# Transformer layer with sparse attention, gated recurrence and routed experts

A Trainium2 kernel in raw Bass, and a series of changes to it. Each change is traced through the code, then its result is given.

The kernel gives each engine one instruction stream and orders the streams with counting semaphores. `sync` fills a four-slot weight ring and later the expert weights, `tensor` multiplies into eight PSUM banks, `scalar` and `vector` move and transform the results, and `gpsimd` gathers token rows by index. The tail first runs a shared expert over four token tiles, then loops over `n_steps` routed passes of up to 128 tokens, unrolled by four: gather, transpose, gate and up, transpose, down, store. Expert outputs pass through two `yb_` buffers into `y_d`, from which eight rows per token are gathered, weighted, added to `acc` and normalised. Buffers are reused in turn, and each semaphore threshold says which earlier reader or writer must have finished.

## The inputs

The reference program's inputs, by name, type and shape:

~~~text
x: float32 [1, 512, 1024]
c: float32 [1, 1024]
w_ada: float32 [1, 1024, 6144]
b_ada: float32 [1, 6144]
w_in: float32 [1, 1024, 3272]
kv_norm_g: float32 [1, 128]
w_uk: float32 [1, 8, 64, 128]
w_uv: float32 [1, 8, 128, 64]
rel_bias: float32 [32, 8]
hgrn_lb: float32 [1, 512]
gnorm_g: float32 [1, 128]
w_out: float32 [1, 1024, 1024]
ln1_g: float32 [1, 1024]
ln1_b: float32 [1, 1024]
w_router: float32 [1, 1024, 64]
router_bias: float32 [1, 64]
w_gate: float32 [1, 64, 1024, 256]
w_up: float32 [1, 64, 1024, 256]
w_down: float32 [1, 64, 256, 1024]
ws_gate: float32 [1, 1024, 256]
ws_up: float32 [1, 1024, 256]
ws_down: float32 [1, 256, 1024]
ln2_g: float32 [1, 1024]
ln2_b: float32 [1, 1024]
~~~

## The kernel

This version passes the check below. Parts that the changes do not touch are left out, as marked.

~~~python
from contextlib import ExitStack
import concourse.bass as bass
import numpy as np
from concourse import mybir
F32 = mybir.dt.float32
BF16 = mybir.dt.bfloat16
I32 = mybir.dt.int32
ALU = mybir.AluOpType
ACT = mybir.ActivationFunctionType
AX_X = mybir.AxisListType.X
P = 128
T, D = 512, 1024
NT = T // P
KD = D // P
HA, DA, R = 8, 64, 128
TOPK = 128
HB, DK = 4, 128
NE, ED, NG, TG, EK = 64, 256, 8, 4, 8
KF = ED // P
ALPHA = 2.0 ** 0.25
ATTN_SCALE = DA ** -0.5
IDX_SCALE = (8 ** -0.5) * (64 ** -0.5)
ROUTED_SCALE = 2.5
NEG = -1.0e30
FILL = -3.0e38
TAKEN = -3.4e38
RING = 4
W = 512
NBIAS = 640
LEVELS = [64, 32, 16, 8, 4, 2, 1]
MAXPASS = NT
UNROLL = 4
OOB = 4096
def level_masks():
    s, t = np.arange(P)[:, None], np.arange(P)[None, :]
    out = [(s // (2 * m) == t // (2 * m)) & (s % (2 * m) < m) & (t % (2 * m) >= m) for m in LEVELS]
    return np.stack(out + [s == t], 1).astype(np.uint8).reshape(P, -1)
def bucket_onehot():
    starts = [8, 12, 16, 23, 32, 46, 64, 91]
    out = np.zeros((32, NBIAS), np.float32)
    for m in range(NBIAS):
        rel = m - (T - 1)
        n = abs(rel)
        b = n if n < 8 else 7 + sum(n >= x for x in starts)
        out[b + (16 if rel > 0 else 0), m] = 1.0
    return out
def build(nc, x, c, w_ada, b_ada, w_in, kv_norm_g, w_uk, w_uv, rel_bias, hgrn_lb, gnorm_g, w_out,
# ... lines 48 to 56 left out
    vbias_d = nc.dram_tensor("bias_by_position", (HA, P, NBIAS), F32).ap()
    u2_d = nc.dram_tensor("u2_rows", (T, D), F32).ap()
    y_d = nc.dram_tensor("expert_rows", (T * EK + P, D), F32).ap()
    with ExitStack() as ctx:
        def sb(name, shape, dt=F32, at=ctx):
            return at.enter_context(nc.sbuf_tensor(name, shape, dt))
        def sem(name):
            return ctx.enter_context(nc.semaphore(name))
        ps = [ctx.enter_context(nc.psum_tensor(f"ps{i}", [P, 512], F32)) for i in range(8)]
# ... lines 66 to 121 left out
        PT = big1[:].rearrange("p a (h n) -> p a h n", n=P)
# ... lines 123 to 125 left out
        wx = sb("wx", [P, UNROLL, 6, D])
        acc = sb("acc", [P, NT, D])
        xg = sb("xg", [P, 2, D])
        xT = sb("xT", [P, 2, KD, P])
        yb_ = sb("yrow", [P, 2, D])
        hs = sb("hs", [P, 2, ED])
        hT = sb("hT", [P, 2, KF, P])
        sel1 = sb("sel1", [P, 2, NT, P], BF16)
        gates = sb("gates", [P, NT, NE])
        akey = sb("akey", [P, NT, NE])
        posr = sb("posr", [P, NT, MAXPASS * NE + 8])
        idxf = sb("idxf", [P, 2])
        idx = sb("idx", [P, 4], I32)
        slot8 = sb("slot8", [P, NT, EK])
        slot8i = sb("slot8i", [P, NT * EK], I32)
        gate8 = sb("gate8", [P, NT * EK])
        rt = sb("rt", [P, 6, NT * NE])
        grp = sb("grp", [P, NT * 8 * 12])
        maskb = sb("maskb", [P, NT, NE], BF16)
        nit = sb("nit", [1, 2], I32)
        u2T = wx[:, 1, 0:4, :].rearrange("p a (b n) -> p (a b) n", n=T)
        const_ready = sem("const_ready")
        small_loaded = sem("small_loaded")
        x_loaded = sem("x_loaded")
        ring_full = [sem(f"ring_full{i}") for i in range(RING)]
        ada_used = sem("ada_used")
        z_used = sem("z_used")
        acc_ready = sem("acc_ready")
        cols_summed = sem("cols_summed")
        cols_ready = sem("cols_ready")
        xt_done = sem("xt_done")
        ut_ready = sem("ut_ready")
        z_done = sem("z_done")
        z_evac = sem("z_evac")
        rel_done = sem("rel_done")
        rel_relu = sem("rel_relu")
        rel_used = sem("rel_used")
# ... lines 163 to 222 left out
            def __init__(self, eng, own):
                self.eng, self.own, self.n = eng, own, 0
            def __call__(self, ins):
                ins.then_inc(self.own, 1)
                self.n += 1
            def wait(self):
                self.eng.wait_ge(self.own, self.n)
# ... lines 230 to 241 left out
        def unit_full(eng, n):
            eng.wait_ge(ring_full[n % RING], full_at[n])
        def unit_free(eng, n):
            eng.wait_ge(ada_used if units[n][0] == "ada" else z_used, used_before[n])
        zs = list(range(17 + 12))
        block_cols = [0, 128, 384, 768]
        NSMALL = 13
        NSTEP = NT * HA + 4
        r_read = sem("r_read")
        u2_ready = sem("u2_ready")
        def layernorm(dve, step, r, dst, t, done):
            step(dve.scalar_tensor_tensor(out=r, in0=dst, scalar=ALPHA, in1=r, op0=ALU.mult, op1=ALU.add))
            step.wait()
# ... lines 255 to 266 left out
            step.wait()
            dve.tensor_tensor(dst, r, lnrow[:, 1, :], ALU.add).then_inc(done, 1)
        shared_loaded = sem("shared_loaded")
        rout_done = sem("rout_done")
# ... lines 271 to 306 left out
        VIRT = NT
        def slot_weights(s):
            w = wx[:, s, :, :].rearrange("p a n -> p (a n)")
            return (w[:, 0:2048].rearrange("p (j n) -> p j n", j=KD), w[:, 2048:4096].rearrange("p (j n) -> p j n", j=KD),
                    w[:, 4096:6144].rearrange("p (j n) -> p j n", j=KF))
        def flat_weights(s):
            w = wx[:, s, :, :].rearrange("p a n -> p (a n)")
            return w[:, 0:2048], w[:, 2048:4096], w[:, 4096:6144]
        def steps(eng):
            eng.wait_ge(route_ready, 1)
            return eng.value_load(nit[0:1, 0:1], min_val=NE, max_val=MAXPASS * NE)
        def sync_tail(sp):
# ... lines 319 to 322 left out
            def load(s, e):
                for dst, src in zip(flat_weights(s), (wg_v, wu_v, wd_v)):
                    sp.dma_start(dst, src[e] if isinstance(e, int) else src[bass.ds(e, 1)].rearrange("o p n -> (o p) n"))\
                        .then_inc(w_full[s], 16)
            load(0, 0)
            for t in range(NT):
# ... lines 329 to 334 left out
            load(3, 3)
            sp.wait_ge(y2_done, VIRT)
            load(1, 1)
            load(2, 2)
            n_steps = steps(sp)
            def store(u, row, waits, stored):
                sp.wait_ge(y_stored, stored)
                sp.wait_ge(y2_act, waits)
                sp.wait_ge(y2_dve, waits)
                sp.dma_start(y_d[bass.ds(row, P), :], yb_[:, u % 2, :]).then_inc(y_stored, 16)
            def first_row(col):
                return sp.value_load(base_i[0:1, bass.ds(col, 1)], min_val=0, max_val=T * EK)
            n16 = sp.snap(n_steps * 16)
            with sp.Fori(0, n_steps - UNROLL, UNROLL) as i:
                i16 = sp.snap(i * 16)
                for u in range(UNROLL):
                    done = sp.snap(i + (VIRT + u + 1))
                    stored = sp.snap(i16 + (u + 4) * 16)
                    row = first_row(i + u)
                    e = sp.snap((i + (UNROLL + u)) % NE)
                    sp.wait_ge(y2_done, done)
                    load(u, e)
                    store(u, row, done, stored)
            for u in range(UNROLL):
                done = sp.snap(n_steps + (VIRT + u + 1 - UNROLL))
                row = first_row(n_steps + (u - UNROLL))
                stored = n16 + u * 16
                done = sp.snap(sp.to_reg(done), min_val=1, max_val=1024)
                store(u, row, done, stored)
            for t in range(NT):
                sp.wait_ge(row_out, t + 1)
                sp.dma_start(out_t[:, t, :], x1[:, t, :]).then_inc(out_stored, 16)
            sp.wait_ge(out_stored, 16 * NT)
        def pool_tail(pool):
            for t in range(NT):
                pool.wait_ge(x1_ready, t + 1)
                if t >= 2:
                    pool.wait_ge(u2t_done, 2 * (t - 1))
                    pool.wait_ge(u2_stored[t % 2], 16)
                pool.tensor_tensor(u2[:, t % 2, :], x1[:, t, :], mods[:, 2, :], ALU.mult).then_inc(u2_half, 1)
                pool.wait_ge(u2_half, t + 1)
                pool.tensor_tensor(u2[:, t % 2, :], u2[:, t % 2, :], mods[:, 1, :], ALU.add).then_inc(u2_ready, 1)
            pool.wait_ge(u2t_done, 2 * NT)
            pool.memset(tri8[:], 1.0).then_inc(tri8_ready, 1)
            pool.wait_ge(tri8_ready, 1)
            v = tri8[:].rearrange("p (a b) -> p a b", b=NG)
            pool.affine_select(out=v, in_=v, compare_op=ALU.is_gt, fill=0.0, base=0, pattern=[[1, NG], [-1, NG]],
                               channel_multiplier=0).then_inc(tri8_ready, 1)
            pool.memset(xg[:, 0, :], 0.0).then_inc(xg_zero, 1)
            pool.memset(xg[:, 1, :], 0.0).then_inc(xg_zero, 1)
            pool.memset(posr[:, :, MAXPASS * NE:], -1.0e6).then_inc(xg_zero, 1)
            pool.memset(yb_[:, 0, 0:1], 0.0).then_inc(y_stored, 32)
            pool.memset(yb_[:, 1, 0:1], 0.0).then_inc(y_stored, 32)
            for t in range(2):
                pool.wait_ge(u2_stored[t], 32)
            pool.wait_ge(xg_zero, 3)
            def gather(col, buf, bound=T - 1):
                pool.indirect_dma_start(out=xg[:, buf, :], out_offset=None, in_=u2_d[:, :],
                                        in_offset=bass.IndirectOffsetOnAxis(ap=idx[:, col:col + 1], axis=0),
                                        bounds_check=bound, oob_is_err=False).then_inc(gathered[buf], 16)
            for k in range(2):
                pool.wait_ge(idx_ready, k + 1)
                gather(k, k)
            n_steps = steps(pool)
            last, zero = pool.alloc_register("last_row"), pool.alloc_register("row_zero")
            pool.reg_mov(zero, 0)
            with pool.Fori(0, n_steps, UNROLL) as i:
                for u in range(UNROLL):
                    pool.wait_ge(idx_ready, i + (u + 3))
                    pool.reg_add(last, zero, T - 1)
                    gather((u + 2) % 4, u % 2, last)
            pool.wait_ge(y_stored, 16 * n_steps + 64)
            for b_ in range(2):
                pool.wait_ge(gathered[b_], 8 * n_steps + 16)
            for s in range(UNROLL):
                pool.wait_ge(w_full[s], 12 * n_steps)
            pool.reg_add(last, zero, T * EK - 1)
            for t in range(NT):
                if t >= 2:
                    pool.wait_ge(yg_used, t - 1)
                for k in range(EK):
                    pool.indirect_dma_start(out=yg[t % 2][:, k, :], out_offset=None, in_=y_d[0:T * EK, :],
                                            in_offset=bass.IndirectOffsetOnAxis(ap=slot8i[:, t * EK + k:t * EK + k + 1], axis=0),
                                            bounds_check=last, oob_is_err=False).then_inc(yg_loaded[t % 2], 16)
        def act_tail(act):
            act.wait_ge(rout_done, 1)
            act.activation(rt[:, 0, :], ps[6][:, 0:NT * NE], ACT.Exp, scale=-1.0).then_inc(rout_exp, 1)
            def silu_gate(n, u):
                act.wait_ge(gu_done, n + 1)
                if not isinstance(n, int) or n >= 2:
                    act.wait_ge(ht_done, n - 1)
                act.activation(hs[:, u % 2, :], ps[u % 2][:, 0:ED], ACT.Silu).then_inc(silu_ready, 1)
            def turned(n, u):
                act.wait_ge(ht_done, n + 1)
                if not isinstance(n, int) or n >= 2:
                    act.wait_ge(y2_done, n - 1)
                act.activation(hT[:, u % 2, :, :], ps[4][:, 0:ED].rearrange("p (j n) -> p j n", n=P),
                               ACT.Copy).then_inc(ht_ready, 1)
            def rows_half(col_wait):
                act.wait_ge(xt2_done, col_wait)
            for t in range(NT):
                silu_gate(t, t)
                turned(t, t)
                act.wait_ge(y2_done, t + 1)
                act.wait_ge(u2_stored[0], 32)
                act.wait_ge(u2_stored[1], 32)
                act.activation(acc[:, t, 0:512], ps[6][:], ACT.Copy).then_inc(y2_act, 1)
            act.wait_ge(xt2_done, 1)
            act.activation(xT[:, 0, 0:4, :], ps[2][:].rearrange("p (j n) -> p j n", n=P), ACT.Copy).then_inc(xt2_act, 1)
            n_steps = steps(act)
            with act.Fori(0, n_steps, UNROLL) as i:
                for u in range(UNROLL):
                    silu_gate(i + (VIRT + u), u)
                    act.wait_ge(xt2_done, i + (u + 2))
                    act.activation(xT[:, (u + 1) % 2, 0:4, :], ps[2][:].rearrange("p (j n) -> p j n", n=P),
                                   ACT.Copy).then_inc(xt2_act, 1)
                    turned(i + (VIRT + u), u)
                    act.wait_ge(y2_done, i + (VIRT + u + 1))
                    act.wait_ge(y_stored, 16 * i + (16 * u + 48))
                    act.activation(yb_[:, u % 2, 0:512], ps[6][:], ACT.Copy).then_inc(y2_act, 1)
            for t in range(NT):
                act.wait_ge(r_ready, NT + t + 1)
                act.activation(stat[:, 33:34], stat[:, 32:33], ACT.Sqrt).then_inc(r_std, 1)
        def pe_tail(pe):
            pe.wait_ge(u2t_ready, 2 * NT)
            for t in range(NT):
                for j in range(KD):
                    mm = pe.matmul(ps[6][:, t * NE:(t + 1) * NE], u2T[:, j, t * P:(t + 1) * P], wr[:, j, :],
                                   start=(j == 0), stop=(j == KD - 1))
            mm.then_inc(rout_done, 1)
            def gate_up(n, u, s, lhs):
                if not isinstance(n, int) or n >= 2:
                    pe.wait_ge(h_ready, n - 1)
                for k, w in enumerate(slot_weights(s)[0:2]):
                    for j in range(KD):
                        mm = pe.matmul(ps[u % 2][:, k * ED:(k + 1) * ED], lhs(j), w[:, j, :],
                                       start=(j == 0), stop=(j == KD - 1))
                mm.then_inc(gu_done, 1)
            def turn_h(n, u):
                pe.wait_ge(h_ready, n + 1)
                if not isinstance(n, int) or n >= 1:
                    pe.wait_ge(ht_ready, n)
                for j in range(KF):
                    mm = pe.transpose(ps[4][:, j * P:(j + 1) * P], hs[:, u % 2, j::KF], ident[:])
                mm.then_inc(ht_done, 1)
            def down(n, u, s):
                pe.wait_ge(ht_ready, n + 1)
                if not isinstance(n, int) or n >= 1:
                    pe.wait_ge(y2_act, n)
                    pe.wait_ge(y2_dve, n)
                w = slot_weights(s)[2]
                for half in range(2):
                    for j in range(KF):
                        mm = pe.matmul(ps[6 + half][:], hT[:, u % 2, j, :], w[:, j, half * 512:half * 512 + 512],
                                       start=(j == 0), stop=(j == KF - 1))
                mm.then_inc(y2_done, 1)
            def places():
                pe.wait_ge(mask_ready, 1)
                for t in range(NT):
                    for q in range(t):
                        pe.matmul(ps[2][:, t * NE:(t + 1) * NE], onesb[:], maskb[:, q, :], start=(q == 0), stop=False)
                    pe.matmul(ps[2][:, t * NE:(t + 1) * NE], trib[:], maskb[:, t, :], start=(t == 0), stop=True)
                for t in range(NT):
                    mm = pe.matmul(ps[3][:, 0:NE], onesb[:], maskb[:, t, :], start=(t == 0), stop=(t == NT - 1))
                mm.then_inc(pos_done, 1)
            pe.wait_ge(shared_loaded, 48)
            pe.wait_ge(rout_exp, 1)
            for t in range(NT):
                gate_up(t, t, 2, lambda j: u2T[:, j, t * P:(t + 1) * P])
                if t == 3:
                    places()
                turn_h(t, t)
                down(t, t, 2)
            def tokens_of(n, k):
                pe.wait_ge(hot_ready, n + 1)
                if not isinstance(n, int) or n >= 1:
                    pe.wait_ge(idx_ready, n)
                for t in range(NT):
                    pe.matmul(ps[5][:, 0:1], sel1[:, k % 2, t, :], tok_hi[:, t:t + 1], start=(t == 0), stop=False)
                    mm = pe.matmul(ps[5][:, 0:1], sel1[:, k % 2, t, :], tok_lo[:], start=False, stop=(t == NT - 1))
                mm.then_inc(idx_done, 1)
            def turn_rows(buf):
                for k in range(2):
                    for j in range(4):
                        mm = pe.transpose(ps[2 + k][:, j * P:(j + 1) * P], xg[:, buf, 4 * k + j::KD], ident[:])
                mm.then_inc(xt2_done, 1)
            tokens_of(0, 0)
            tokens_of(1, 1)
            pe.wait_ge(gathered[0], 16)
            turn_rows(0)
            n_steps = steps(pe)
            with pe.Fori(0, n_steps, UNROLL) as i:
                for u in range(UNROLL):
                    pe.wait_ge(w_full[u], 12 * i + 48)
                    pe.wait_ge(xt2_act, i + (u + 1))
                    pe.wait_ge(xt2_dve, i + (u + 1))
                    gate_up(i + (VIRT + u), u, u, lambda j: xT[:, u % 2, j, :])
                    pe.wait_ge(gathered[(u + 1) % 2], 8 * i + 16 * ((u + 1) // 2 + 1))
                    turn_rows((u + 1) % 2)
                    turn_h(i + (VIRT + u), u)
                    tokens_of(i + (u + 2), u)
                    down(i + (VIRT + u), u, u)
        def dve_tail(dve, step):
            sc, sel, gs, m_, tmp, tmp2 = (rt[:, k, :] for k in range(6))
            G = NT * NG
            def seq(ins):
                step(ins)
                step.wait()
            dve.wait_ge(rout_exp, 1)
            dve.wait_ge(tri8_ready, 2)
            seq(dve.tensor_scalar(sc, sc, 1.0, None, ALU.add))
            seq(dve.reciprocal(sc, sc))
            seq(dve.tensor_tensor(sel.rearrange("p (t e) -> p t e", e=NE), sc.rearrange("p (t e) -> p t e", e=NE),
                                  rbias[:].unsqueeze(1).broadcast_to([P, NT, NE]), ALU.add))
# ... lines 549 to 554 left out
            this = g4.unsqueeze(3).broadcast_to([P, NT, NG, NG])
            sq = lambda a: a.rearrange("p (t g h) -> p t g h", g=NG, h=NG)
            step(dve.tensor_tensor(sq(tmp), other, this, ALU.is_gt))
            seq(dve.tensor_tensor(sq(tmp2), other, this, ALU.is_equal))
# ... lines 559 to 615 left out
            def output_slots():
                for t in range(NT):
                    seq(dve.max(slot8[:, t, :], akey[:, t, :]))
                    seq(dve.tensor_scalar(slot8i[:, t * EK:(t + 1) * EK], slot8[:, t, :], -1.0, None, ALU.add))
                    hit = rt[:, 4:6, :].rearrange("p a n -> p (a n)").rearrange("p (k e) -> p k e", e=NE)
                    seq(dve.tensor_tensor(hit, akey[:, t, :].unsqueeze(1).broadcast_to([P, EK, NE]),
                                          slot8[:, t, :].unsqueeze(2).broadcast_to([P, EK, NE]), ALU.is_equal))
                    seq(dve.tensor_tensor(hit, hit, gates[:, t, :].unsqueeze(1).broadcast_to([P, EK, NE]), ALU.mult))
                    seq(dve.tensor_reduce(gate8[:, t * EK:(t + 1) * EK], hit, AX_X, ALU.add))
            def gate_times_up(n, u):
                dve.wait_ge(silu_ready, n + 1)
                dve.tensor_tensor(hs[:, u % 2, :], hs[:, u % 2, :], ps[u % 2][:, ED:2 * ED], ALU.mult).then_inc(h_ready, 1)
            for t in range(NT):
                gate_times_up(t, t)
                if t == 3:
                    places()
                dve.wait_ge(y2_done, t + 1)
                dve.wait_ge(u2_stored[0], 32)
                dve.wait_ge(u2_stored[1], 32)
                dve.tensor_copy(acc[:, t, 512:1024], ps[7][:]).then_inc(y2_dve, 1)
            output_slots()
            def one_hots(n, col, k):
                if not isinstance(n, int) or n >= 2:
                    dve.wait_ge(idx_done, n - 1)
                dve.tensor_tensor(sel1[:, k % 2, :, :], slot_row[:].unsqueeze(1).broadcast_to([P, NT, P]),
                                  col.broadcast_to([P, NT, P]), ALU.is_equal).then_inc(hot_ready, 1)
            def indices(n, k):
                dve.wait_ge(idx_done, n + 1)
                dve.tensor_scalar(idx[:, k % 4:k % 4 + 1], ps[5][:, 0:1], float(OOB), None, ALU.add).then_inc(idx_ready, 1)
            for k in range(2):
                one_hots(k, posr[:, :, k:k + 1], k)
                indices(k, k)
            dve.wait_ge(xt2_done, 1)
            dve.tensor_copy(xT[:, 0, 4:8, :], ps[3][:].rearrange("p (j n) -> p j n", n=P)).then_inc(xt2_dve, 1)
            n_steps = steps(dve)
            with dve.Fori(0, n_steps, UNROLL) as i:
                for u in range(UNROLL):
                    gate_times_up(i + (VIRT + u), u)
                    one_hots(i + (u + 2), posr[:, :, bass.ds(i + (u + 2), 1)], u)
                    dve.wait_ge(xt2_done, i + (u + 2))
                    dve.tensor_copy(xT[:, (u + 1) % 2, 4:8, :],
                                    ps[3][:].rearrange("p (j n) -> p j n", n=P)).then_inc(xt2_dve, 1)
                    indices(i + (u + 2), u + 2)
                    dve.wait_ge(y2_done, i + (VIRT + u + 1))
                    dve.wait_ge(y_stored, 16 * i + (16 * u + 48))
                    dve.tensor_copy(yb_[:, u % 2, 512:1024], ps[7][:]).then_inc(y2_dve, 1)
            dve.wait_ge(ln_loaded, 64)
            for t in range(NT):
                dve.wait_ge(yg_loaded[t % 2], 16 * EK * (t // 2 + 1))
                for k in range(EK):
                    ins = dve.scalar_tensor_tensor(out=acc[:, t, :], in0=yg[t % 2][:, k, :],
                                                   scalar=gate8[:, t * EK + k:t * EK + k + 1], in1=acc[:, t, :],
                                                   op0=ALU.mult, op1=ALU.add)
                    if k < EK - 1:
                        seq(ins)
                    else:
                        ins.then_inc(yg_used, 1)
                dve.wait_ge(yg_used, t + 1)
                seq(dve.tensor_tensor(acc[:, t, :], acc[:, t, :], mods[:, 3, :], ALU.mult))
                layernorm(dve, step, acc[:, t, :], x1[:, t, :], NT + t, row_out)
        block = ctx.enter_context(nc.Block())
        @block.sync
        def _(sp):
            sp.dma_start(xin[:], x_t).then_inc(x_loaded, 16)
            for n, (kind, parts) in enumerate(units):
                if n >= RING:
                    unit_free(sp, n - RING)
                src = {"ada": ada_v, "z": win_v, "out": wout_v}[kind]
                for at, col, w in parts:
                    sp.dma_start(ring[:, n % RING, :, at:at + w], src[:, :, col:col + w]).then_inc(ring_full[n % RING], 16)
                if n == ADA1 - 1:
                    sp.wait_ge(vb_ready, 1)
                    sp.dma_start(vbias_d, vb.unsqueeze(1).broadcast_to([HA, P, NBIAS])).then_inc(vb_stored, 16)
            sync_tail(sp)
        @block.gpsimd
        def _(pool):
            step = Steps(pool, p_seq)
            step(pool.memset(ident[:], 0.0))
            step(pool.memset(onesb[:], 1.0))
            pool.memset(ones[:], 1.0).then_inc(const_ready, 1)
            step.wait()
            pool.affine_select(out=ident[:], in_=ident[:], compare_op=ALU.not_equal, fill=1.0, base=0,
                               pattern=[[-1, P]], channel_multiplier=1).then_inc(const_ready, 1)
            pool.affine_select(out=trib[:], in_=onesb[:], compare_op=ALU.is_gt, fill=0.0, base=0,
                               pattern=[[1, P]], channel_multiplier=-1).then_inc(const_ready, 1)
            pool.wait_ge(const_ready, 2)
            pool.tensor_copy(identb[:], ident[:]).then_inc(const_ready, 1)
            pool.iota(slot_row[:], pattern=[[1, P]], base=0, channel_multiplier=0,
                      allow_small_or_imprecise_dtypes=True).then_inc(const_ready, 1)
            pool.iota(tok_hi[:], pattern=[[P, NT]], base=-OOB, channel_multiplier=0,
                      allow_small_or_imprecise_dtypes=True).then_inc(const_ready, 1)
            pool.iota(tok_lo[:], pattern=[[0, 1]], base=0, channel_multiplier=1,
                      allow_small_or_imprecise_dtypes=True).then_inc(const_ready, 1)
            pool.wait_ge(rel_done, 24)
            pool.memset(at_, 0.0).then_inc(at_zero, 1)
            pool_tail(pool)
        NCONST = 7
        @block.scalar
        def _(act):
            step = Steps(act, a_seq)
            def small_load(dst, src):
                act.dma_start(dst, src).then_inc(small_loaded, 16)
            small_load(ccol[:, 0, :], c[0].rearrange("(p j) -> p j", j=KD))
            small_load(bcol[:], b_ada[0, 0:2 * D].rearrange("(m p j) -> p m j", m=2, j=KD))
            small_load(kvg[:], kv_norm_g[0:1, :].broadcast_to([P, R]))
            small_load(gng[:], gnorm_g[0:1, :].broadcast_to([P, DK]))
            small_load(relb[:], rel_bias)
            small_load(onehot, onehot_d)
            small_load(wuk[:], w_uk[0].rearrange("(m a) e r -> (a e) m r", a=2))
            small_load(wuv[:], w_uv[0].rearrange("h r e -> r h e"))
            small_load(rbias[:], router_bias[0:1, :].broadcast_to([P, NE]))
            small_load(wr[:], w_router[0].rearrange("(p j) e -> p j e", j=KD))
            small_load(lmask[:].rearrange("p a n -> p (a n)"), masks_d)
            act.wait_ge(small_loaded, 16 * 11)
            act.activation(ccol[:, 1, :], ccol[:, 0, :], ACT.Silu).then_inc(cols_ready, 1)
            act.wait_ge(cols_ready, 3)
            for j in range(KD):
                act.wait_ge(xt_done, j + 1)
                act.activation(uT[:, j, :], ps[j % 4][:], ACT.Identity, scale=mcol[:, 1, j:j + 1],
                               bias=mcol[:, 0, j:j + 1]).then_inc(ut_ready, 1)
            zc = [0]
            def evac(dst, func=ACT.Identity, src=None, scale=1.0):
                n = zc[0]
                act.wait_ge(z_done, n + 1)
                act.activation(dst, ps[n % 4][:] if src is None else src(ps[n % 4]), func, scale=scale).then_inc(z_evac, 1)
                zc[0] += 1
            for m in range(4):
                evac(iqT[:, m, :])
            evac(ikT[:])
            for t in range(NT):
                act.wait_ge(z_done, zc[0] + 1)
                act.activation(iw[:, t, :], ps[zc[0] % 4][:, 0:8], ACT.Copy, scale=IDX_SCALE)
                evac(ckv[:, t, :], src=lambda b: b[:, 8:8 + R])
            n = 0
            for b in (3, 2, 1):
# ... lines 751 to 768 left out
            act.activation(vb[:, 0:512], ps[6][0:HA, :], ACT.Copy)
            act.activation(vb[:, 512:NBIAS], ps[7][0:HA, 0:128], ACT.Copy).then_inc(vb_ready, 1)
            act.wait_ge(ckv_var, 1)
            act.activation(small[:, 8:12], small[:, 4:8], ACT.Sqrt).then_inc(ckv_std, 1)
            act.wait_ge(ct_done, 1)
            act.activation(cT[:], ps[4][:], ACT.Copy).then_inc(ct_ready, 1)
            act.wait_ge(lf_dve, 1)
            act.wait_ge(z_evac, zc[0])
# ... lines 777 to 792 left out
            for c_ in range(NT - 1):
                act.wait_ge(ket_done, c_ + 1)
                act.activation(ke_tok[:, c_, :], ps[c_][:], ACT.Copy).then_inc(ket_ready, 1)
            for c_ in range(NT):
                act.wait_ge(o_done, c_ + 1)
# ... lines 798 to 803 left out
                act.activation(ybT[:, :, c_ * P:(c_ + 1) * P], ps[c_ % 2][:].rearrange("p (h n) -> p h n", n=P),
                               ACT.Copy).then_inc(ybt_ready, 1)
            act.wait_ge(vb_stored, 16)
            act.dma_start(biasT, bass.AP(tensor=vbias_d.tensor, offset=vbias_d.offset + P - 1,
                                         ap=[[NBIAS - 1, P], [P * NBIAS, HA], [1, 512]])).then_inc(bias_loaded, 16)
            for m in range(4):
                act.dma_start(mods[:, m, :], b_ada[0:1, (2 + m) * D:(3 + m) * D].broadcast_to([P, D])).then_inc(brow_loaded, 16)
            act.dma_start(x1, x_t).then_inc(xre_loaded, 16)
            for h in range(HA):
                act.wait_ge(ql_done, h + 1)
                act.activation(q_lat[:, h, :], ps[h % 4][:], ACT.Copy, scale=ATTN_SCALE).then_inc(ql_ready, 1)
            act.wait_ge(ql_done, HA)
            act.dma_start(lnrow[:, 0, :], ln1_g[0:1, :].broadcast_to([P, D])).then_inc(ln_loaded, 16)
            act.dma_start(lnrow[:, 1, :], ln1_b[0:1, :].broadcast_to([P, D])).then_inc(ln_loaded, 16)
            for s in range(NSTEP):
# ... lines 819 to 828 left out
                if 0 <= s - 1 < NT * HA:
# ... lines 830 to 834 left out
                    act.activation(PT[:, 0:b + 1, h, :],
                                   ps[2 + n % 2][:, 0:P * (b + 1)].rearrange("p (k n) -> p k n", n=P),
                                   ACT.Copy).then_inc(pt_ready, 1)
                if s >= 2 and (s - 2) % 4 == 3 and s - 2 < NT * HA:
                    g = (s - 2) // 4
                    act.wait_ge(ot_done, g + 1)
                    if g >= 2:
                        act.wait_ge(y_done, g - 1)
                    act.activation(oT[:, g % 2, :], ps[4 + g % 2][:], ACT.Copy).then_inc(ot_ready, 1)
                if s >= 4 and (s - 4) % 8 == 7 and s - 4 < NT * HA:
                    b = (s - 4) // 8
                    act.wait_ge(yat_done, b + 1)
                    act.activation(yaT[:, :, b * P:(b + 1) * P], ps[7][:].rearrange("p (k n) -> p k n", n=P),
                                   ACT.Copy).then_inc(yat_ready, 1)
            for t in range(NT):
                act.wait_ge(r_ready, t + 1)
                act.activation(stat[:, 33:34], stat[:, 32:33], ACT.Sqrt).then_inc(r_std, 1)
                for k in range(2):
# ... lines 853 to 855 left out
                    act.activation(u2T[:, 4 * k:4 * k + 4, t * P:(t + 1) * P],
                                   ps[4 + k][:].rearrange("p (j n) -> p j n", n=P), ACT.Copy).then_inc(u2t_ready, 1)
            act_tail(act)
        @block.tensor
        def _(pe):
            pe.wait_ge(const_ready, NCONST)
            pe.wait_ge(x_loaded, 16)
            def x_chunk(j):
                if j >= 4:
                    pe.wait_ge(ut_ready, j - 3)
                for t in range(NT):
                    mm = pe.transpose(ps[j % 4][:, t * P:(t + 1) * P], xin[:, t, j::KD], ident[:])
                mm.then_inc(xt_done, 1)
# ... lines 869 to 879 left out
            def z_bank():
                n = zc[0]
                zc[0] += 1
                if n < 4:
                    pe.wait_ge(ut_ready, KD)
                else:
                    pe.wait_ge(z_evac, n - 3)
                return ps[n % 4]
            def feature_tile(unit, col):
                bank = z_bank()
                for j in range(KD):
                    mm = pe.matmul(bank[:], ring[:, unit % RING, j, col:col + P], uT[:, j, :],
                                   start=(j == 0), stop=(j == KD - 1))
                mm.then_inc(z_done, 1)
            def token_tile(unit, t, col, w):
                bank = z_bank()
                for j in range(KD):
                    mm = pe.matmul(bank[:, 0:w], uT[:, j, t * P:(t + 1) * P], ring[:, unit % RING, j, col:col + w],
                                   start=(j == 0), stop=(j == KD - 1))
                mm.then_inc(z_done, 1)
            def unit_done():
                pe.matmul(ps[6][:, 0:1], ident[:], ones[:, 0:1], start=True, stop=True).then_inc(z_used, 1)
# ... lines 902 to 922 left out
                for m in range(4):
                    feature_tile(unit, m * P)
                unit_done()
            for unit in (Z0 + 4, Z0 + 5):
                unit_full(pe, unit)
                for t in range(NT):
                    token_tile(unit, t, 0, W)
                unit_done()
            unit_full(pe, Z0 + 6)
            for m in range(4):
                feature_tile(Z0 + 6, m * P)
            unit_done()
            pe.wait_ge(small_loaded, 16 * 11)
            pe.matmul(ps[6][0:HA, 0:512], relb[:], onehot[:, 0:512], start=True, stop=True).then_inc(vb_done, 1)
            pe.matmul(ps[7][0:HA, 0:128], relb[:], onehot[:, 512:NBIAS], start=True, stop=True).then_inc(vb_done, 1)
            pe.wait_ge(ckv_ready, NT)
            for t in range(NT):
                mm = pe.transpose(ps[4][:, t * P:(t + 1) * P], ckv[:, t, :], ident[:])
            mm.then_inc(ct_done, 1)
            pe.wait_ge(z_evac, zc[0])
            for L in range(1 + len(LEVELS)):
                if L == 0:
                    pe.wait_ge(lf_dve, 3)
                    k_, q_ = kT, qT
                else:
                    pe.wait_ge(qk_ready, L)
                    k_, q_ = ke, qe
# ... lines 950 to 967 left out
            def to_features(c_):
                pe.wait_ge(o_norm, c_ + 1)
                if c_ < 2:
                    pe.wait_ge(ket_ready, c_ + 1)
                else:
                    pe.wait_ge(ybt_ready, c_ - 1)
                for h in range(HB):
                    mm = pe.transpose(ps[c_ % 2][:, h * P:(h + 1) * P], adaacc[:, 1, h * P:(h + 1) * P], ident[:])
                mm.then_inc(ybt_done, 1)
# ... lines 977 to 1061 left out
            def project(t):
                if t >= 2:
                    pe.wait_ge(r_read, t - 1)
                for half in range(2):
                    for j in range(KD):
                        src = yaT if j < 4 else ybT
                        mm = pe.matmul(ps[2 * (t % 2) + half][:], src[:, j % 4, t * P:(t + 1) * P],
                                       ring[:, (OUT0 + half) % RING, j, :], start=(j == 0), stop=(j == KD - 1))
                mm.then_inc(wo_done, 1)
            def turn_u2(t):
                pe.wait_ge(u2_ready, t + 1)
                for k in range(2):
                    if t >= 1:
                        pe.wait_ge(u2t_ready, 2 * t - 1 + k)
                    for j in range(4):
                        mm = pe.transpose(ps[4 + k][:, j * P:(j + 1) * P], u2[:, t % 2, 4 * k + j::KD], ident[:])
                    mm.then_inc(u2t_done, 1)
# ... lines 1079 to 1091 left out
        def _(dve):
            step = Steps(dve, v_seq)
            def ada_unit(n, j, dst):
                if j == 0:
                    unit_full(dve, n)
                    ins = dve.tensor_scalar(dst, ring[:, n % RING, 0, :], ccol[:, 1, 0:1], None, ALU.mult)
                else:
                    step.wait()
                    ins = dve.scalar_tensor_tensor(out=dst, in0=ring[:, n % RING, j, :], scalar=ccol[:, 1, j:j + 1],
                                                   in1=dst, op0=ALU.mult, op1=ALU.add)
                if j == KD - 1:
                    ins.then_inc(ada_used, 1)
                else:
                    step(ins)
            dve.wait_ge(cols_ready, 1)
            for n in range(4):
                for j in range(KD):
                    ada_unit(n, j, big2[:, n // 2, (n % 2) * W:(n % 2) * W + W])
            dve.wait_ge(cols_summed, 1)
            dve.tensor_tensor(mcol[:, 0, :], ps[7][:, 0:KD], bcol[:, 0, :], ALU.add).then_inc(cols_ready, 1)
            dve.scalar_tensor_tensor(out=mcol[:, 1, :], in0=ps[7][:, KD:2 * KD], scalar=1.0, in1=bcol[:, 1, :],
                                     op0=ALU.add, op1=ALU.add).then_inc(cols_ready, 1)
            dve.wait_ge(z_evac, 9)
            for t in range(NT):
                step(dve.tensor_tensor_reduce(adaacc[:, 0, t * R:(t + 1) * R], ckv[:, t, :], ckv[:, t, :], 1.0 / R, 0.0, ALU.mult,
                                              ALU.add, small[:, t:t + 1]))
            step.wait()
            dve.tensor_scalar(small[:, 4:8], small[:, 0:4], 1e-6, None, ALU.add).then_inc(ckv_var, 1)
            n = 0
            for b in (3, 2, 1):
                w = P * (b + 1)
                sc = scores[:, b, 0:w]
                for h in range(8):
                    dve.wait_ge(rel_relu, n + 1)
                    if h == 0:
                        dve.tensor_scalar(sc, work[:, n % 2, 0:w], iw[:, b, 0:1], None, ALU.mult).then_inc(rel_used, 1)
                    else:
                        dve.wait_ge(rel_used, n)
                        dve.scalar_tensor_tensor(out=sc, in0=work[:, n % 2, 0:w], scalar=iw[:, b, h:h + 1], in1=sc,
# ... lines 1131 to 1170 left out
            def merge(L):
                li = len(LEVELS) if L == 0 else L - 1
                for h in range(HB):
                    dve.wait_ge(att_done, 4 * L + h + 1)
                    dve.copy_predicated(at_[:, h * 512:(h + 1) * 512].rearrange("p (c n) -> p c n", n=P),
                                        lmask[:, li, :].unsqueeze(1).broadcast_to([P, NT, P]),
                                        ps[4 * (L % 2) + h][:].rearrange("p (c n) -> p c n", n=P)).then_inc(att_used, 1)
# ... lines 1178 to 1291 left out
def kernel(**inputs):
# ... lines 1293 to 1300 left out
    for name in names:
        a = _np.ascontiguousarray(inputs[name])
        arrays[f"in_{name}"] = a
        args.append(nc.dram_tensor(f"in_{name}", a.shape, mybir.dt.from_np(a.dtype), kind="ExternalInput").ap())
    out = nc.dram_tensor("out_0", (1, T, D), F32, kind="ExternalOutput").ap()
# ... lines 1306 to 1310 left out
~~~

## The check

Each version is built for the chip and then run in the instruction-level simulator with its race detector on. The run must end, and the outputs must be finite and agree with the reference within bounds. A version can fail by a data race (a PSUM bank conflict among them), a semaphore race, a deadlock, NaN or inf, wrong values, a read of memory that it has not written, or a refusal by the build. The simulator fills memory that was never written with NaN and refuses most reads of bytes that still belong to an earlier tile.

## Change 1, to the kernel above

~~~diff
--- before.py
+++ after.py
@@ -147,6 +147,7 @@
         const_ready = sem("const_ready")
         small_loaded = sem("small_loaded")
         x_loaded = sem("x_loaded")
+        c_loaded = sem("c_loaded")
         ring_full = [sem(f"ring_full{i}") for i in range(RING)]
         ada_used = sem("ada_used")
         z_used = sem("z_used")
@@ -648,17 +649,26 @@
             dve.wait_ge(xt2_done, 1)
             dve.tensor_copy(xT[:, 0, 4:8, :], ps[3][:].rearrange("p (j n) -> p j n", n=P)).then_inc(xt2_dve, 1)
             n_steps = steps(dve)
-            with dve.Fori(0, n_steps, UNROLL) as i:
+            def rows_out(i, u):
+                dve.wait_ge(y2_done, i + (VIRT + u + 1))
+                dve.wait_ge(y_stored, 16 * i + (16 * u + 48))
+                dve.tensor_copy(yb_[:, u % 2, 512:1024], ps[7][:]).then_inc(y2_dve, 1)
+            def expert(i, u):
+                col = slice(u + 2, u + 3) if isinstance(i, int) else bass.ds(i + (u + 2), 1)
+                one_hots(i + (u + 2), posr[:, :, col], u)
+                gate_times_up(i + (VIRT + u), u)
+                indices(i + (u + 2), u + 2)
+                dve.wait_ge(xt2_done, i + (u + 2))
+                dve.tensor_copy(xT[:, (u + 1) % 2, 4:8, :],
+                                ps[3][:].rearrange("p (j n) -> p j n", n=P)).then_inc(xt2_dve, 1)
+                if not isinstance(i, int) or u >= 1:
+                    rows_out(i, u - 1)
+            for u in range(UNROLL):
+                expert(0, u)
+            with dve.Fori(UNROLL, n_steps, UNROLL) as i:
                 for u in range(UNROLL):
-                    gate_times_up(i + (VIRT + u), u)
-                    one_hots(i + (u + 2), posr[:, :, bass.ds(i + (u + 2), 1)], u)
-                    dve.wait_ge(xt2_done, i + (u + 2))
-                    dve.tensor_copy(xT[:, (u + 1) % 2, 4:8, :],
-                                    ps[3][:].rearrange("p (j n) -> p j n", n=P)).then_inc(xt2_dve, 1)
-                    indices(i + (u + 2), u + 2)
-                    dve.wait_ge(y2_done, i + (VIRT + u + 1))
-                    dve.wait_ge(y_stored, 16 * i + (16 * u + 48))
-                    dve.tensor_copy(yb_[:, u % 2, 512:1024], ps[7][:]).then_inc(y2_dve, 1)
+                    expert(i, u)
+            rows_out(n_steps, -1)
             dve.wait_ge(ln_loaded, 64)
             for t in range(NT):
                 dve.wait_ge(yg_loaded[t % 2], 16 * EK * (t // 2 + 1))
@@ -676,8 +686,9 @@
         block = ctx.enter_context(nc.Block())
         @block.sync
         def _(sp):
-            sp.dma_start(xin[:], x_t).then_inc(x_loaded, 16)
             for n, (kind, parts) in enumerate(units):
+                if n == RING:
+                    sp.dma_start(xin[:], x_t).then_inc(x_loaded, 16)
                 if n >= RING:
                     unit_free(sp, n - RING)
                 src = {"ada": ada_v, "z": win_v, "out": wout_v}[kind]
@@ -715,8 +726,11 @@
             step = Steps(act, a_seq)
             def small_load(dst, src):
                 act.dma_start(dst, src).then_inc(small_loaded, 16)
-            small_load(ccol[:, 0, :], c[0].rearrange("(p j) -> p j", j=KD))
+            act.dma_start(ccol[:, 0, :], c[0].rearrange("(p j) -> p j", j=KD)).then_inc(c_loaded, 16)
+            act.wait_ge(c_loaded, 16)
+            act.activation(ccol[:, 1, :], ccol[:, 0, :], ACT.Silu).then_inc(cols_ready, 1)
             small_load(bcol[:], b_ada[0, 0:2 * D].rearrange("(m p j) -> p m j", m=2, j=KD))
+            act.wait_ge(ring_full[1], 16)
             small_load(kvg[:], kv_norm_g[0:1, :].broadcast_to([P, R]))
             small_load(gng[:], gnorm_g[0:1, :].broadcast_to([P, DK]))
             small_load(relb[:], rel_bias)
@@ -726,8 +740,6 @@
             small_load(rbias[:], router_bias[0:1, :].broadcast_to([P, NE]))
             small_load(wr[:], w_router[0].rearrange("(p j) e -> p j e", j=KD))
             small_load(lmask[:].rearrange("p a n -> p (a n)"), masks_d)
-            act.wait_ge(small_loaded, 16 * 11)
-            act.activation(ccol[:, 1, :], ccol[:, 0, :], ACT.Silu).then_inc(cols_ready, 1)
             act.wait_ge(cols_ready, 3)
             for j in range(KD):
                 act.wait_ge(xt_done, j + 1)
@@ -932,7 +944,7 @@
             for m in range(4):
                 feature_tile(Z0 + 6, m * P)
             unit_done()
-            pe.wait_ge(small_loaded, 16 * 11)
+            pe.wait_ge(small_loaded, 16 * 10)
             pe.matmul(ps[6][0:HA, 0:512], relb[:], onehot[:, 0:512], start=True, stop=True).then_inc(vb_done, 1)
             pe.matmul(ps[7][0:HA, 0:128], relb[:], onehot[:, 512:NBIAS], start=True, stop=True).then_inc(vb_done, 1)
             pe.wait_ge(ckv_ready, NT)
@@ -1108,6 +1120,7 @@
                 for j in range(KD):
                     ada_unit(n, j, big2[:, n // 2, (n % 2) * W:(n % 2) * W + W])
             dve.wait_ge(cols_summed, 1)
+            dve.wait_ge(small_loaded, 16 * 10)
             dve.tensor_tensor(mcol[:, 0, :], ps[7][:, 0:KD], bcol[:, 0, :], ALU.add).then_inc(cols_ready, 1)
             dve.scalar_tensor_tensor(out=mcol[:, 1, :], in0=ps[7][:, KD:2 * KD], scalar=1.0, in1=bcol[:, 1, :],
                                      op0=ALU.add, op1=ALU.add).then_inc(cols_ready, 1)
~~~

This change peels and reorders the `dve_tail` expert loop so that `rows_out` runs one expert late, and reorders the opening loads, giving `c` its own semaphore `c_loaded`. Two things are to be checked: whether every `y2_dve` count that `down` waits for is reachable without a cycle of waits, and whether every reader of a small load is ordered after it by the new `small_loaded` waits.

Step n of `dve` runs `one_hots` n+2, `gate_times_up` 4+n, `indices` n+2, the `xT` copy, then `rows_out` for n-1. On `pe`, `down(4+n)` waits for `y2_dve` 4+n: four shared copies plus `rows_out` 0 to n-1. Ahead of it stand `gate_up`, `turn_rows`, `turn_h` and `tokens_of(n+2)`, which need from `dve` only the first two instructions of step n and earlier steps. They supply `xt2_done` n+2 and `idx_done` n+3; the preceding `down` supplies `y2_done` n+4. `rows_out` n-1 also asks for `y_stored` 16n+32, which is `pool`'s 64 plus stores 0 to n-3. Every count is reachable, and `rows_out(n_steps, -1)` gives the last.

Ten `small_load` calls remain, 160 increments. `c` reaches the Silu through `c_loaded`. `dve` waits for `16 * 10` before `bcol`; `act` passes `act.wait_ge(cols_ready, 3)`, whose last two increments follow that wait; `pe` waits for `16 * 10` before `relb`. `ring_full[1]` comes from unit 1, which `sp` loads unconditionally. Readers follow their loads.

Verdict: it passes the check.

Result: the version passed the check.

## Change 2, to the kernel above

~~~diff
--- before.py
+++ after.py
@@ -357,13 +357,12 @@
                     store(u, row, done, stored)
             for u in range(UNROLL):
                 done = sp.snap(n_steps + (VIRT + u + 1 - UNROLL))
+                stored = sp.snap((n_steps + (u + 2 - UNROLL)) * 16)
                 row = first_row(n_steps + (u - UNROLL))
-                stored = n16 + u * 16
-                done = sp.snap(sp.to_reg(done), min_val=1, max_val=1024)
                 store(u, row, done, stored)
             for t in range(NT):
                 sp.wait_ge(row_out, t + 1)
-                sp.dma_start(out_t[:, t, :], x1[:, t, :]).then_inc(out_stored, 16)
+                sp.dma_start(out_t[:, t, :], acc[:, t, :]).then_inc(out_stored, 16)
             sp.wait_ge(out_stored, 16 * NT)
         def pool_tail(pool):
             for t in range(NT):
~~~

This change lowers the `y_stored` threshold of the last `UNROLL` stores, drops the re-bounding of `done`, and writes the output from `acc` instead of `x1`. Two things are to be checked: whether the rows of `y_d` that stores in flight together write need no order between them, and whether `acc[:, t, :]` holds the finished rows when `row_out` reaches `t + 1`.

A store writes 128 rows, `y_d[bass.ds(row, P), :]`, at a run-time `row`. `steps` loads `n_steps` with `min_val=NE`, at least 64, so 8192 or more rows go into the 4224 of `y_d`: blocks overlap and stores need an order. `pool` starts `y_stored` at 64, and the loop lets expert n store at 16n+64, after every earlier store.

The first tail store is expert n_steps-4, full count 16·n_steps; it now asks for 16·n_steps-32. Its `y2_act` and `y2_dve` waits add a little, since those copies waited for 16·n_steps-16. The store of expert n_steps-5 raises the count to 16·n_steps, so nothing awaits it. The Trainium skill's page "DMA: Bandwidth & Descriptors" says that sharing a queue does not order two DMAs' writes. These two writes of `y_d` race.

`row_out` is counted by `dve.tensor_tensor(dst, r, lnrow[:, 1, :], ALU.add)`, with `dst` in `x1` and `r` in `acc`. `acc` lacks that addition, a second fault, but `sp` reads it only after the tail stores, so the race is met first.

Verdict: it fails with a data race.

Result: the version failed with a data race.

~~~text
RaceCondition: Single-core race (core 0)
WRITE(expert_rows) without proper synchronization with prior op WRITE(expert_rows) that updates y_stored to 1024, but this WRITE only waited on y_stored >= 1008. Both are SDMA packets (numbered per (queue, engine) ring, over the whole run, in the order their producers registered them): prior is packets on HWDGE queue of SP (qSPDynamicHW) engines 0,1,2,3,4,5,6,7,8,9,10,11,12,13,14,15 (#285 on engine 0); current is packets on HWDGE queue of SP (qSPDynamicHW) engines 0,1,2,3,4,5,6,7,8,9,10,11,12,13,14,15 (#286 on engine 0): the two DMAs spray these bytes over their engines differently (or the sim [cut]
[cut]
~~~

## Change 3, on top of change 1

~~~diff
--- before.py
+++ after.py
@@ -147,7 +147,6 @@
         const_ready = sem("const_ready")
         small_loaded = sem("small_loaded")
         x_loaded = sem("x_loaded")
-        c_loaded = sem("c_loaded")
         ring_full = [sem(f"ring_full{i}") for i in range(RING)]
         ada_used = sem("ada_used")
         z_used = sem("z_used")
@@ -686,9 +685,8 @@
         block = ctx.enter_context(nc.Block())
         @block.sync
         def _(sp):
+            sp.dma_start(xin[:], x_t).then_inc(x_loaded, 16)
             for n, (kind, parts) in enumerate(units):
-                if n == RING:
-                    sp.dma_start(xin[:], x_t).then_inc(x_loaded, 16)
                 if n >= RING:
                     unit_free(sp, n - RING)
                 src = {"ada": ada_v, "z": win_v, "out": wout_v}[kind]
@@ -726,11 +724,8 @@
             step = Steps(act, a_seq)
             def small_load(dst, src):
                 act.dma_start(dst, src).then_inc(small_loaded, 16)
-            act.dma_start(ccol[:, 0, :], c[0].rearrange("(p j) -> p j", j=KD)).then_inc(c_loaded, 16)
-            act.wait_ge(c_loaded, 16)
-            act.activation(ccol[:, 1, :], ccol[:, 0, :], ACT.Silu).then_inc(cols_ready, 1)
+            small_load(ccol[:, 0, :], c[0].rearrange("(p j) -> p j", j=KD))
             small_load(bcol[:], b_ada[0, 0:2 * D].rearrange("(m p j) -> p m j", m=2, j=KD))
-            act.wait_ge(ring_full[1], 16)
             small_load(kvg[:], kv_norm_g[0:1, :].broadcast_to([P, R]))
             small_load(gng[:], gnorm_g[0:1, :].broadcast_to([P, DK]))
             small_load(relb[:], rel_bias)
@@ -740,6 +735,8 @@
             small_load(rbias[:], router_bias[0:1, :].broadcast_to([P, NE]))
             small_load(wr[:], w_router[0].rearrange("(p j) e -> p j e", j=KD))
             small_load(lmask[:].rearrange("p a n -> p (a n)"), masks_d)
+            act.wait_ge(small_loaded, 16 * 11)
+            act.activation(ccol[:, 1, :], ccol[:, 0, :], ACT.Silu).then_inc(cols_ready, 1)
             act.wait_ge(cols_ready, 3)
             for j in range(KD):
                 act.wait_ge(xt_done, j + 1)
@@ -944,7 +941,7 @@
             for m in range(4):
                 feature_tile(Z0 + 6, m * P)
             unit_done()
-            pe.wait_ge(small_loaded, 16 * 10)
+            pe.wait_ge(small_loaded, 16 * 11)
             pe.matmul(ps[6][0:HA, 0:512], relb[:], onehot[:, 0:512], start=True, stop=True).then_inc(vb_done, 1)
             pe.matmul(ps[7][0:HA, 0:128], relb[:], onehot[:, 512:NBIAS], start=True, stop=True).then_inc(vb_done, 1)
             pe.wait_ge(ckv_ready, NT)
@@ -1120,7 +1117,6 @@
                 for j in range(KD):
                     ada_unit(n, j, big2[:, n // 2, (n % 2) * W:(n % 2) * W + W])
             dve.wait_ge(cols_summed, 1)
-            dve.wait_ge(small_loaded, 16 * 10)
             dve.tensor_tensor(mcol[:, 0, :], ps[7][:, 0:KD], bcol[:, 0, :], ALU.add).then_inc(cols_ready, 1)
             dve.scalar_tensor_tensor(out=mcol[:, 1, :], in0=ps[7][:, KD:2 * KD], scalar=1.0, in1=bcol[:, 1, :],
                                      op0=ALU.add, op1=ALU.add).then_inc(cols_ready, 1)
~~~

This change puts the opening loads back in their earlier order, removes `c_loaded` and counts `c` in `small_loaded` again, while the reordered `dve_tail` loop stays. Two things are to be checked: whether the `16 * 11` waits equal the increments that the small loads give, and whether the reads of `bcol` on `dve` are ordered after its load through `cols_ready` and `cols_summed`.

`small_load` is called for `ccol`, `bcol`, `kvg`, `gng`, `relb`, `onehot`, `wuk`, `wuv`, `rbias`, `wr` and `lmask`. That is eleven loads of 16, so `small_loaded` ends at 176. `act` waits for `16 * 11` after it has issued all eleven, and `pe` waits for the same total before its `relb` matmul. The threshold is the whole sum, so it is reachable, and passing it means that every load has landed, whatever order they finish in.

The Silu follows `act`'s wait and gives `cols_ready` its first increment. `dve` opens with `dve.wait_ge(cols_ready, 1)`, before any `ada_unit`, so its later reads of `bcol`, past `cols_summed`, come after all eleven loads. `cols_summed` then has only `ps[7]` to cover. The two `mcol` instructions bring `cols_ready` to 3, which `act` awaits next.

`sp` issues the `xin` load with no wait before it, and `pe` still waits for `x_loaded` 16. The `dve_tail` loop waits on none of the semaphores edited here, so its order stands.

Verdict: it passes the check.

Result: the version passed the check.

## Change 4, on top of change 1

~~~diff
--- before.py
+++ after.py
@@ -443,16 +443,24 @@
             act.wait_ge(xt2_done, 1)
             act.activation(xT[:, 0, 0:4, :], ps[2][:].rearrange("p (j n) -> p j n", n=P), ACT.Copy).then_inc(xt2_act, 1)
             n_steps = steps(act)
-            with act.Fori(0, n_steps, UNROLL) as i:
+            def rows_out(i, u):
+                act.wait_ge(y2_done, i + (VIRT + u + 1))
+                act.wait_ge(y_stored, 16 * i + (16 * u + 48))
+                act.activation(yb_[:, u % 2, 0:512], ps[6][:], ACT.Copy).then_inc(y2_act, 1)
+            def expert(i, u):
+                silu_gate(i + (VIRT + u), u)
+                act.wait_ge(xt2_done, i + (u + 2))
+                act.activation(xT[:, (u + 1) % 2, 0:4, :], ps[2][:].rearrange("p (j n) -> p j n", n=P),
+                               ACT.Copy).then_inc(xt2_act, 1)
+                if not isinstance(i, int) or u >= 1:
+                    rows_out(i, u - 1)
+                turned(i + (VIRT + u), u)
+            for u in range(UNROLL):
+                expert(0, u)
+            with act.Fori(UNROLL, n_steps, UNROLL) as i:
                 for u in range(UNROLL):
-                    silu_gate(i + (VIRT + u), u)
-                    act.wait_ge(xt2_done, i + (u + 2))
-                    act.activation(xT[:, (u + 1) % 2, 0:4, :], ps[2][:].rearrange("p (j n) -> p j n", n=P),
-                                   ACT.Copy).then_inc(xt2_act, 1)
-                    turned(i + (VIRT + u), u)
-                    act.wait_ge(y2_done, i + (VIRT + u + 1))
-                    act.wait_ge(y_stored, 16 * i + (16 * u + 48))
-                    act.activation(yb_[:, u % 2, 0:512], ps[6][:], ACT.Copy).then_inc(y2_act, 1)
+                    expert(i, u)
+            rows_out(n_steps, -1)
             for t in range(NT):
                 act.wait_ge(r_ready, NT + t + 1)
                 act.activation(stat[:, 33:34], stat[:, 32:33], ACT.Sqrt).then_inc(r_std, 1)
@@ -524,17 +532,23 @@
             pe.wait_ge(gathered[0], 16)
             turn_rows(0)
             n_steps = steps(pe)
-            with pe.Fori(0, n_steps, UNROLL) as i:
+            def expert(i, u):
+                pe.wait_ge(w_full[u], 12 * i + 48)
+                pe.wait_ge(xt2_act, i + (u + 1))
+                pe.wait_ge(xt2_dve, i + (u + 1))
+                gate_up(i + (VIRT + u), u, u, lambda j: xT[:, u % 2, j, :])
+                tokens_of(i + (u + 2), u)
+                pe.wait_ge(gathered[(u + 1) % 2], 8 * i + 16 * ((u + 1) // 2 + 1))
+                turn_rows((u + 1) % 2)
+                if not isinstance(i, int) or u >= 1:
+                    down(i + (VIRT + u - 1), u - 1, (u - 1) % UNROLL)
+                turn_h(i + (VIRT + u), u)
+            for u in range(UNROLL):
+                expert(0, u)
+            with pe.Fori(UNROLL, n_steps, UNROLL) as i:
                 for u in range(UNROLL):
-                    pe.wait_ge(w_full[u], 12 * i + 48)
-                    pe.wait_ge(xt2_act, i + (u + 1))
-                    pe.wait_ge(xt2_dve, i + (u + 1))
-                    gate_up(i + (VIRT + u), u, u, lambda j: xT[:, u % 2, j, :])
-                    pe.wait_ge(gathered[(u + 1) % 2], 8 * i + 16 * ((u + 1) // 2 + 1))
-                    turn_rows((u + 1) % 2)
-                    turn_h(i + (VIRT + u), u)
-                    tokens_of(i + (u + 2), u)
-                    down(i + (VIRT + u), u, u)
+                    expert(i, u)
+            down(n_steps + (VIRT - 1), UNROLL - 1, UNROLL - 1)
         def dve_tail(dve, step):
             sc, sel, gs, m_, tmp, tmp2 = (rt[:, k, :] for k in range(6))
             G = NT * NG
~~~

This change peels the expert loops of `act_tail` and `pe_tail`, moves `down` and `rows_out` one expert later, and issues `tokens_of` before `turn_rows`. Two things are to be checked: whether the waits of `pe`, `act` and `dve` can all be met in the new orders, and whether the gather that the earlier `idx_ready` releases writes an `xg` buffer that `turn_rows` has finished reading.

Step n of `pe` is now `gate_up` 4+n, `tokens_of` n+2, `turn_rows`, `down` 3+n, `turn_h` 4+n. `down` 3+n needs `ht_ready` n+4 and `y2_act`, `y2_dve` n+3. `act` gives the first two in step n-1 by `rows_out` n-2 and `turned` 3+n, whose inputs, `down` 2+n and `turn_h` 3+n, are in `pe` step n-1; `dve` gives `rows_out` n-2 in its step n-1. `turn_h` 4+n needs `gate_times_up` 4+n, ahead of which step n of `act` and `dve` has only `silu_gate` and `one_hots`. `rows_out` n-1 on both engines then needs `y2_done` n+4, already issued by `down` 3+n. No circle closes, and the trailing `down` and `rows_out` finish expert n_steps-1.

Gather n+2 writes `xg` buffer n%2 after `idx_ready` n+3, hence after `tokens_of` n+2. That buffer's reader, `turn_rows` of step n-1, precedes it on `pe`, and the Trainium skill's page "TensorE: Matmul & The Clock Gate" says matmuls complete in program order. Step n's `turn_rows` reads buffer (n+1)%2, so the gather is safe.

Verdict: it passes the check.

Result: the version passed the check.

## Change 5, on top of change 4

~~~diff
--- before.py
+++ after.py
@@ -1134,7 +1134,6 @@
                 for j in range(KD):
                     ada_unit(n, j, big2[:, n // 2, (n % 2) * W:(n % 2) * W + W])
             dve.wait_ge(cols_summed, 1)
-            dve.wait_ge(small_loaded, 16 * 10)
             dve.tensor_tensor(mcol[:, 0, :], ps[7][:, 0:KD], bcol[:, 0, :], ALU.add).then_inc(cols_ready, 1)
             dve.scalar_tensor_tensor(out=mcol[:, 1, :], in0=ps[7][:, KD:2 * KD], scalar=1.0, in1=bcol[:, 1, :],
                                      op0=ALU.add, op1=ALU.add).then_inc(cols_ready, 1)
~~~

This change removes the wait of `dve` for `small_loaded` to reach `16 * 10` before it computes `mcol` from `ps[7]` and `bcol`. Two things are to be checked: whether some remaining wait orders the load of `bcol` before `dve` reads it, and whether later `dve` readers of small loads, such as those of `lmask` and `rbias`, are still ordered after their loads.

`act` issues the `bcol` load after `c_loaded` and the Silu, so `cols_ready` 1 shows only that `c` has landed. The load's own signal is `small_loaded`. Ahead of the `mcol` line `dve` waits for `cols_ready` 1, for `ring_full` in `unit_full`, and for `cols_summed`, which covers the sums in `ps[7]`. On `pe` there is `pe.wait_ge(small_loaded, 16 * 10)`, after the tiles of `Z0 + 6`. Before them on `pe`, the first four banks wait in `z_bank` for `ut_ready` to reach `KD`; `act` gives that only past `act.wait_ge(cols_ready, 3)`, and increments two and three are the `mcol` instructions themselves. So this wait follows the read. `dve.tensor_tensor(mcol[:, 0, :], ps[7][:, 0:KD], bcol[:, 0, :], ALU.add)` reads `bcol` with none of its 16 increments awaited.

`rbias` is read after `rout_exp`, which follows `rout_done`, given by `pe` after its `16 * 10` wait. `merge` reads `lmask` after `att_done`, for banks of the `pe` loop over `L` that follows the same wait. Those reads stay ordered; the read of `bcol` races with its load.

Verdict: it fails with a data race.

Result: the version failed with a data race.

~~~text
RaceCondition: Single-core race (core 0)
READ(bcol) without proper synchronization with prior op WRITE(bcol) that updates small_loaded to 16, but this READ only waited on small_loaded >= 0. The prior op is SDMA packets on HWDGE queue of Activation (qActDynamicHW) engines 0,1,2,3,4,5,6,7,8,9,10,11,12,13,14,15 (#1 on engine 0).
Prior Instruction I-570 : ACT DMACopy out=[dt.float32@bcol_set:[[16, 128], [8, 2], [1, 8]]] in=[dt.float32@in_b_ada_set:[[8, 128], [1024, 2], [1, 8]]] queue=qActDynamicHW mode=Copy oob_is_err=True cce_op=AluOpType.bypass single_packet=False ant_dge_precooked=True  update:S[small_loaded]+=16
[cut]
~~~

## Change 6, on top of change 4

~~~diff
--- before.py
+++ after.py
@@ -443,24 +443,16 @@
             act.wait_ge(xt2_done, 1)
             act.activation(xT[:, 0, 0:4, :], ps[2][:].rearrange("p (j n) -> p j n", n=P), ACT.Copy).then_inc(xt2_act, 1)
             n_steps = steps(act)
-            def rows_out(i, u):
-                act.wait_ge(y2_done, i + (VIRT + u + 1))
-                act.wait_ge(y_stored, 16 * i + (16 * u + 48))
-                act.activation(yb_[:, u % 2, 0:512], ps[6][:], ACT.Copy).then_inc(y2_act, 1)
-            def expert(i, u):
-                silu_gate(i + (VIRT + u), u)
-                act.wait_ge(xt2_done, i + (u + 2))
-                act.activation(xT[:, (u + 1) % 2, 0:4, :], ps[2][:].rearrange("p (j n) -> p j n", n=P),
-                               ACT.Copy).then_inc(xt2_act, 1)
-                if not isinstance(i, int) or u >= 1:
-                    rows_out(i, u - 1)
-                turned(i + (VIRT + u), u)
-            for u in range(UNROLL):
-                expert(0, u)
-            with act.Fori(UNROLL, n_steps, UNROLL) as i:
+            with act.Fori(0, n_steps, UNROLL) as i:
                 for u in range(UNROLL):
-                    expert(i, u)
-            rows_out(n_steps, -1)
+                    silu_gate(i + (VIRT + u), u)
+                    act.wait_ge(xt2_done, i + (u + 2))
+                    act.activation(xT[:, (u + 1) % 2, 0:4, :], ps[2][:].rearrange("p (j n) -> p j n", n=P),
+                                   ACT.Copy).then_inc(xt2_act, 1)
+                    turned(i + (VIRT + u), u)
+                    act.wait_ge(y2_done, i + (VIRT + u + 1))
+                    act.wait_ge(y_stored, 16 * i + (16 * u + 48))
+                    act.activation(yb_[:, u % 2, 0:512], ps[6][:], ACT.Copy).then_inc(y2_act, 1)
             for t in range(NT):
                 act.wait_ge(r_ready, NT + t + 1)
                 act.activation(stat[:, 33:34], stat[:, 32:33], ACT.Sqrt).then_inc(r_std, 1)
~~~

This change returns the `act_tail` expert loop to its unpeeled order, with `turned` and then the `yb_` copy of the same expert, while `pe_tail` keeps `down` one expert late. Two things are to be checked: whether `pe` can reach `down` for an expert while `act` waits on that expert's `y2_done`, and whether `ht_ready` and `y2_act` counts still match the tiles that `down` uses.

Step n of `act` ends by waiting for `y2_done` n+5, which `down` 4+n gives in `pe` step n+1, before that step's `turn_h`. Ahead of it stand `gate_up` 5+n, `tokens_of` n+3 and `turn_rows`. They need `xt2_act` n+2, given by `act` earlier in step n; `xt2_dve` n+2, `h_ready` n+4 and `idx_ready` n+3, given by `dve` up to step n; and `one_hots` n+3, which follows `rows_out` n-1, whose `y2_done` n+4 came from `pe` step n. In that step of `pe`, `silu_gate` 5+n is wanted only by the `turn_h` after `down`, through `gate_times_up`. So `pe` reaches `down` while `act` waits.

`down` 4+n asks for `ht_ready` n+5: four shared tiles and `turned` of experts 0 to n, the last done in `act` step n before its wait. It asks for `y2_act` n+4: four shared copies and experts 0 to n-1, so `ps[6]` is free. `turned` 6+n rewrites the same half of `hT` only after `y2_done` n+5. After the loop, `down(n_steps + (VIRT - 1), UNROLL - 1, UNROLL - 1)` frees `act`'s last wait.

Verdict: it passes the check.

Result: the version passed the check.

## Change 7, on top of change 4

~~~diff
--- before.py
+++ after.py
@@ -532,23 +532,17 @@
             pe.wait_ge(gathered[0], 16)
             turn_rows(0)
             n_steps = steps(pe)
-            def expert(i, u):
-                pe.wait_ge(w_full[u], 12 * i + 48)
-                pe.wait_ge(xt2_act, i + (u + 1))
-                pe.wait_ge(xt2_dve, i + (u + 1))
-                gate_up(i + (VIRT + u), u, u, lambda j: xT[:, u % 2, j, :])
-                tokens_of(i + (u + 2), u)
-                pe.wait_ge(gathered[(u + 1) % 2], 8 * i + 16 * ((u + 1) // 2 + 1))
-                turn_rows((u + 1) % 2)
-                if not isinstance(i, int) or u >= 1:
-                    down(i + (VIRT + u - 1), u - 1, (u - 1) % UNROLL)
-                turn_h(i + (VIRT + u), u)
-            for u in range(UNROLL):
-                expert(0, u)
-            with pe.Fori(UNROLL, n_steps, UNROLL) as i:
+            with pe.Fori(0, n_steps, UNROLL) as i:
                 for u in range(UNROLL):
-                    expert(i, u)
-            down(n_steps + (VIRT - 1), UNROLL - 1, UNROLL - 1)
+                    pe.wait_ge(w_full[u], 12 * i + 48)
+                    pe.wait_ge(xt2_act, i + (u + 1))
+                    pe.wait_ge(xt2_dve, i + (u + 1))
+                    gate_up(i + (VIRT + u), u, u, lambda j: xT[:, u % 2, j, :])
+                    pe.wait_ge(gathered[(u + 1) % 2], 8 * i + 16 * ((u + 1) // 2 + 1))
+                    turn_rows((u + 1) % 2)
+                    turn_h(i + (VIRT + u), u)
+                    tokens_of(i + (u + 2), u)
+                    down(i + (VIRT + u), u, u)
         def dve_tail(dve, step):
             sc, sel, gs, m_, tmp, tmp2 = (rt[:, k, :] for k in range(6))
             G = NT * NG
~~~

This change returns the `pe_tail` expert loop to its unpeeled order, with `down` in its own expert's step, while `act_tail` and `dve_tail` keep `rows_out` one expert late. Two things are to be checked: whether the `y2_act`, `y2_dve` and `ht_ready` counts that `down` awaits are reachable in those orders, and whether `idx_ready` still releases each gather only after its `xg` buffer is read.

Step n of `pe` is `gate_up` 4+n, `turn_rows`, `turn_h` 4+n, `tokens_of` n+2, `down` 4+n. `down` needs `ht_ready` n+5 and `y2_act`, `y2_dve` n+4. In step n `act` runs `silu_gate`, the `xT` copy, `rows_out` n-1 and `turned` 4+n. These await `gu_done` n+5, `xt2_done` n+2 and `ht_done` n+5, all issued above `down` in this step, and `y2_done` n+4 from `down` 3+n in step n-1. `dve` reaches `rows_out` n-1 after `indices` n+2, which needs `tokens_of` n+2, also above `down`. Their `y_stored` threshold, 16n+32, takes stores 0 to n-3, whose copies were made in earlier steps. No count that `down` 4+n awaits depends on `down` 4+n itself.

Gather n+2 fills `xg` buffer n%2 after `idx_ready` n+3, so after `tokens_of` n+2. The reader of that buffer is `turn_rows` in step n-1, earlier on `pe`; the Trainium skill's page "TensorE: Matmul & The Clock Gate" has matmuls complete in program order. Step n's `turn_rows` uses the other buffer, so the gather overwrites only rows already read.

Verdict: it passes the check.

Result: the version passed the check.
